# A change to a kernel

A Trainium2 kernel in raw Bass for eight cores. Each change is traced through the code before it is run; then its result is given, and at the end why.

## The inputs

From the reference program:

~~~python
D_MODEL = 2048
BATCH = 4
SEQ = 2048
DEPTH = 2
DEC_BATCH = 32
DEC_SEQ = 1
PAST_LEN = 16384
PAGE_SIZE = 128
N_HEADS = 16
KV_HEADS = 4
HEAD_DIM = 64
GROUP = N_HEADS // KV_HEADS
ATTN_W = N_HEADS * HEAD_DIM
KV_W = KV_HEADS * HEAD_DIM
WINDOW = 128
ATTN_SCALE = HEAD_DIM ** -0.5
NEG_INF = -1e30
N_BUCKETS = 32
MAX_DISTANCE = 128
CONV_W = D_MODEL // 4
CONV_K = 3
POOL_W = D_MODEL // 4
POOL_WINDOWS = (2, 4, 8, 16)
N_POOL_GROUPS = 4
POOL_GROUP = POOL_W // N_POOL_GROUPS
POOL_PREV = 15
IN_W = ATTN_W + 2 * KV_W + 3 * CONV_W + POOL_W
D_FF = 5632
DEEPNORM_ALPHA = (2 * DEPTH) ** 0.25
DEEPNORM_BETA = (8 * DEPTH) ** -0.25
LN_EPS = 1e-5
kernel_name = "hymba_swa_conv_pool_deepnorm_step"
def setup_inputs(seed: int = 0) -> dict:
    key = jax.random.key(seed)
    ks = jax.random.split(key, 24)
    nrm = lambda kk, shape, s=1.0: jax.random.normal(kk, shape, jnp.float32) * s
    wc = min(WINDOW, PAST_LEN)
    return {
        'x_prompt': nrm(ks[0], (BATCH, SEQ, D_MODEL)),
        'x_sample': nrm(ks[1], (DEC_BATCH, DEC_SEQ, D_MODEL)),
        'cache_k': nrm(ks[2], (DEPTH, DEC_BATCH, wc, KV_HEADS, HEAD_DIM)),
        'cache_v': nrm(ks[3], (DEPTH, DEC_BATCH, wc, KV_HEADS, HEAD_DIM)),
        'state_conv': nrm(ks[4], (DEPTH, DEC_BATCH, CONV_K - 1, CONV_W)),
        'state_pool': nrm(ks[5], (DEPTH, DEC_BATCH, POOL_PREV, POOL_W)),
        'state_ffn': nrm(ks[6], (DEPTH, DEC_BATCH, CONV_K - 1, 2 * D_FF)),
        'rel_table': nrm(ks[7], (N_BUCKETS, N_HEADS), 0.5),
        'w_in': nrm(ks[8], (DEPTH, D_MODEL, IN_W), D_MODEL ** -0.5),
        'conv_w': nrm(ks[9], (DEPTH, CONV_K, CONV_W), CONV_K ** -0.5),
        'pool_w': nrm(ks[10], (DEPTH, N_POOL_GROUPS, POOL_GROUP, POOL_GROUP), POOL_GROUP ** -0.5),
        'pool_scale': 1.0 + nrm(ks[11], (DEPTH, POOL_W), 0.1),
        'sinks': nrm(ks[12], (DEPTH, N_HEADS), 0.5),
        'w_o': nrm(ks[13], (DEPTH, D_MODEL, D_MODEL), D_MODEL ** -0.5 * DEEPNORM_BETA),
        'ln1_g': 1.0 + nrm(ks[14], (DEPTH, D_MODEL), 0.02),
        'ln1_b': nrm(ks[15], (DEPTH, D_MODEL), 0.02),
        'w_up': nrm(ks[16], (DEPTH, D_MODEL, 2 * D_FF), D_MODEL ** -0.5),
        'ffn_conv_w': nrm(ks[17], (DEPTH, CONV_K, 2 * D_FF), CONV_K ** -0.5),
        'w_down': nrm(ks[18], (DEPTH, D_FF, D_MODEL), D_FF ** -0.5 * DEEPNORM_BETA),
        'ln2_g': 1.0 + nrm(ks[19], (DEPTH, D_MODEL), 0.02),
        'ln2_b': nrm(ks[20], (DEPTH, D_MODEL), 0.02),
    }
~~~

## The kernel

This version passes the check below. Parts that the changes do not touch are left out, as marked.

~~~python
import collections
import contextlib
import math
import numpy as np
import concourse.bass as bass
import concourse.mybir as mybir
from concourse.bass_utils import run_bass_kernel_spmd
F32 = mybir.dt.float32
BF16 = mybir.dt.bfloat16
ALU = mybir.AluOpType
AF = mybir.ActivationFunctionType
AX = mybir.AxisListType
D = 2048
NCH = 16
SEQ = 2048
SHIFT = 34
NMS = (1024 + SHIFT, 1024 - SHIFT)
NS = 4
INW = 3584
DFF = 5632
NPAIR = DFF // 128
NFT = 2 * NPAIR
WIN = 128
ALPHA = 4.0 ** 0.25
SCALE = 64 ** -0.5
EPS = 1e-5
NEG = -1e30
ATTNW = 1024
JBS = [12, 12, 12, 8]
SLOTS = [list(range(0, 12)), [12, 13, 14, 15, 0, 1, 2, 3, 4, 5, 6, 7],
         [8, 9, 10, 11, 0, 1, 2, 3, 4, 5, 6, 7], [12, 13, 14, 15, 8, 9, 10, 11]]
Geo = collections.namedtuple("Geo", "H NM NP NT BASE XB GRP XLD KG")
def geometry(half):
    nm = NMS[half]
    h = 260 if half else 256
    nt = h + nm + NS
    if half:
        g0 = [(128, 512), (512, 896), (896, nt)]
        g1 = [(256, 512)] + g0[1:]
        return Geo(h, nm, h + nm, nt, 128, 0, [g0, g1], g0 + [(0, 128)], [[(0, 512)] + g0[1:], [(128, 512)] + g0[1:]])
    g = [(256, 640), (640, 1024), (1024, nt)]
    return Geo(h, nm, h + nm, nt, 256, 248, [g, g], g, [g, g])
GEO = (geometry(0), geometry(1))
XW = max(g.NT - g.BASE for g in GEO)
XTW = max(g.NT - g.XB for g in GEO)
XGW = [384, 384, max(g.NT - g.GRP[0][2][0] for g in GEO), 128]
NSLOT = 4
NFIRST = 4
class _Ins:
    __slots__ = ("eng", "fn", "deps", "dma", "sig", "val", "semi", "pos", "fsz")
    def __init__(self, eng, fn, dma):
        self.eng = eng
        self.fn = fn
        self.deps = set()
        self.dma = dma
        self.sig = False
        self.val = 0
        self.semi = -1
        self.pos = 0
        self.fsz = 0
class _Rec:
    def __getattr__(self, name):
        return lambda *a, **k: (name, a, k)
_REC = _Rec()
class Prog:
    ENGS = ("pe", "act", "dve", "pool", "sp")
    NDMA = 8
    def __init__(self, nc):
        self.nc = nc
        self.ins = []
        self.lastw = {}
        self.readers = {}
        self.dma_n = {e: 0 for e in self.ENGS}
        self.dma_hist = {e: [] for e in self.ENGS}
        self.npos = {e: 0 for e in self.ENGS}
    def add(self, eng, fn, reads=(), writes=(), dma=False):
        idx = len(self.ins)
        ins = _Ins(eng, fn(_REC), dma)
        psr = [r for r in reads if isinstance(r, tuple) and r[0] == "ps"]
        if psr:
            writes = list(writes) + psr
        for r in reads:
            w = self.lastw.get(r)
            if w is not None:
                ins.deps.add(w)
        for r in writes:
            w = self.lastw.get(r)
            if w is not None:
                ins.deps.add(w)
            rl = self.readers.get(r)
            if rl:
                ins.deps.update(rl)
        for r in reads:
            self.readers.setdefault(r, []).append(idx)
        for r in writes:
            self.lastw[r] = idx
            self.readers[r] = []
        if dma:
            n = self.dma_n[eng]
            self.dma_n[eng] = n + 1
            ins.semi = n % self.NDMA
            ins.val = 16 * (n // self.NDMA + 1)
            hist = self.dma_hist[eng]
            if n >= self.NDMA:
                ins.deps.add(hist[n - self.NDMA])
            hist.append(idx)
        ins.deps.discard(idx)
        ins.pos = self.npos[eng]
        self.npos[eng] += 1
        try:
            o_ = ins.fn[2].get("out")
            ins.fsz = o_.free_size() if o_ is not None else ins.fn[1][0].free_size()
        except Exception:
            ins.fsz = 0
        self.ins.append(ins)
        return idx
    def pe(self, fn, reads=(), writes=()):
        return self.add("pe", fn, reads, writes)
    def act(self, fn, reads=(), writes=()):
        return self.add("act", fn, reads, writes)
    def dve(self, fn, reads=(), writes=()):
        return self.add("dve", fn, reads, writes)
    def dma(self, eng, fn, reads=(), writes=()):
        return self.add(eng, fn, reads, writes, dma=True)
# ... lines 125 to 149 left out
    def self_hazard(self, ins, p):
        return ins.eng in ("dve", "act", "pool") and not p.dma and p.eng == ins.eng
    def run(self, engname, engobj, esem, dsem):
        waited = {}
# ... lines 154 to 179 left out
def emit(nc, flag, progs):
    ENGS = Prog.ENGS
    for p in progs:
        p.settle()
    with contextlib.ExitStack() as st:
        esem = {e: st.enter_context(nc.semaphore(f"es_{e}")) for e in ENGS}
        dsem = {e: [st.enter_context(nc.semaphore(f"ds_{e}{i}")) for i in range(Prog.NDMA)]
                for e in ENGS if any(p.dma_n[e] > 0 for p in progs)}
        block = st.enter_context(nc.Block())
        def both(name, eng):
            v = eng.value_load(flag, min_val=0, max_val=1)
            with eng.If(v == 0):
                progs[0].run(name, eng, esem, dsem)
            with eng.Else():
                progs[1].run(name, eng, esem, dsem)
        block.tensor(lambda e: both("pe", e))
        block.scalar(lambda e: both("act", e))
        block.vector(lambda e: both("dve", e))
        block.gpsimd(lambda e: both("pool", e))
        block.sync(lambda e: both("sp", e))
def fence(P, old, new):
    deps = []
    for o in old:
        w = P.lastw.get(o)
        if w is not None:
            deps.append(w)
        deps.extend(P.readers.get(o, ()))
    for n in new:
        P.readers.setdefault(n, []).extend(deps)
class Slabs:
    def __init__(self, P, tiles):
        self.P, self.tiles = P, tiles
        self.plan = []
        self.loaded = 0
        self.used = 0
        self.released = 0
    def load_next(self):
        i = self.loaded
        if i >= len(self.plan):
            return
        self.loaded += 1
        key, parts, nc_ = self.plan[i]
        t = self.tiles[i % NSLOT]
        for h, (ap, nk) in enumerate(parts):
            self.P.dma("pool", lambda e, t=t, ap=ap, h=h, nk=nk: e.dma_start(out=t[:, h * 2048:h * 2048 + nk * nc_], in_=ap),
                       writes=[("slab", i % NSLOT, h)])
    def get(self, key):
        i = self.used
        assert self.plan[i][0] == key, (self.plan[i][0], key)
        assert i < self.loaded
        self.used += 1
        _, parts, nc_ = self.plan[i]
        t = self.tiles[i % NSLOT]
        half = parts[0][1]
        def lhs(k, m):
            o = (k // half) * 2048 + (k % half) * nc_ + m * 128
            return t[:, o:o + 128], ("slab", i % NSLOT, k // half)
        def full(k):
            o = (k // half) * 2048 + (k % half) * nc_
            return t[:, o:o + nc_], ("slab", i % NSLOT, k // half)
        lhs.full = full
        return lhs
    def release(self):
        self.released += 1
        if self.loaded < self.released + NSLOT:
            self.load_next()
def build():
    nc = bass.Bass("TRN2", target_bir_lowering=False)
    def din(name, shape, dt=F32):
        return nc.dram_tensor(name, list(shape), dt, kind="ExternalInput").ap()
    def dout(name, shape):
        return nc.dram_tensor(name, list(shape), F32, kind="ExternalOutput").ap()
# ... lines 252 to 277 left out
    flag = nc.dram_tensor("flag", [1, 1], mybir.dt.int32, kind="ExternalInput").ap()
# ... lines 279 to 287 left out
    spill = nc.dram_tensor("spill", [128, NCH, XW], F32, kind="Internal").ap()
    st = contextlib.ExitStack()
    with st:
        def sb(name, shape, dt=F32):
            return st.enter_context(nc.sbuf_tensor(name, list(shape), dt))
# ... lines 293 to 296 left out
        SCW = 420
        NSCR = 6
# ... lines 299 to 320 left out
        rden = sb("rden", [128, 512])
        rstd_t = [sb(f"rstd{i}", [128, 384]) for i in range(2)]
        PSB = [st.enter_context(nc.psum_tensor(f"ps{i}", [128, 512], F32)) for i in range(8)]
        def program(half):
            geo = GEO[half]
            H, NP, NT, BASE, XB, GRP, XLD = geo.H, geo.NP, geo.NT, geo.BASE, geo.XB, geo.GRP, geo.XLD
            LB = (NT - 1) // 128
            P = Prog(nc)
            SM = Slabs(P, slab_t)
# ... lines 330 to 332 left out
            def overlay(names, shape, dt=F32):
# ... lines 334 to 345 left out
                v = v[:, 0:per]
                if len(shape) == 1:
                    return v
                letters = "abcdef"[:len(shape)]
                kw = {ch: s for ch, s in zip(letters, shape)}
                return v.rearrange("p (" + " ".join(letters) + ") -> p " + " ".join(letters), **kw)
# ... lines 352 to 365 left out
            NOV = 4
            NSA = NSCR + NOV
# ... lines 368 to 370 left out
            pst = overlay([("pst", g) for g in range(4)], [4, 75])
            ctr = {"ps": 0, "scr": 0, "scra": 0, "n": 0, "acc": 0.0, "ratio": 0.0, "ring": 4, "pool": (1, 3)}
            deferred = []
            side = []
            def ps_next():
                i = ctr["ps"] = (ctr["ps"] + 1) % ctr["ring"]
                return PSB[i], ("ps", i)
            def scr_next():
                i = ctr["scr"] % NSCR
                ctr["scr"] += 1
                return scr[i], ("scr", i)
            def scra_next():
                i = ctr["scra"] % NSA
                ctr["scra"] += 1
                return scra[i]
            def side_step():
                while side:
                    try:
                        next(side[0])
                        return
                    except StopIteration:
                        side.pop(0)
            def tick():
                ctr["n"] += 1
                while deferred and deferred[0][0] <= ctr["n"]:
                    deferred.pop(0)[1]()
                ctr["acc"] += ctr["ratio"]
                while ctr["acc"] >= 1.0:
                    ctr["acc"] -= 1.0
                    side_step()
            def drain():
                while side:
                    side_step()
                ctr["acc"] = 0.0
            def flush():
                while deferred:
                    deferred.pop(0)[1]()
            def defer(n, fn):
                deferred.append((ctr["n"] + n, fn))
                deferred.sort(key=lambda t: t[0])
            def blks(lo, hi):
                return range(lo // 128, (hi - 1) // 128 + 1)
            def Xr(c, lo, hi):
                return [("X", c, b) for b in blks(lo, hi)]
            def xTr(c, lo, hi):
                return [("xT", c, b) for b in blks(lo, hi)]
            def Hr(c, lo, hi):
                return [("H", c, b) for b in blks(lo, hi)]
            def Hap(c, lo, hi, p0=0, p1=128):
                return H_t[p0:p1, c, lo - BASE:hi - BASE]
            def xTap(c, lo, hi):
                return xT_t[:, c, lo - BASE:hi - BASE]
            def mm(ps, psr, sl, m, ks, rhs, lo, hi):
                nk = len(ks)
                for i, k in enumerate(ks):
                    lap, lres = sl(i, m)
                    rap, rres = rhs(k, lo, hi)
                    P.pe(lambda e, lap=lap, rap=rap, i=i: e.matmul(ps[:, 0:hi - lo], lhsT=lap, rhs=rap, start=(i == 0), stop=(i == nk - 1)),
                         reads=[lres] + rres, writes=[psr])
            def rhsX(k, lo, hi):
                return X_t[:, k, lo - XB:hi - XB], Xr(k, lo, hi)
            def rhsH(k, lo, hi):
                return Hap(k, lo, hi), Hr(k, lo, hi)
            K16 = list(range(16))
            def load(q, dst, src, res):
                P.dma(q, lambda e: e.dma_start(out=dst, in_=src), writes=res)
            def lnv(l, c, which):
                return lnp_s[:, c, l * 4 + which:l * 4 + which + 1]
            def lna(l, c, which):
                return lna_s[:, c, l * 4 + which:l * 4 + which + 1]
            TQ = [0, 1, 2, 3, 4, 5, 6, 7]
            for l in range(2):
                def wi(i):
                    return [(w_in[l, i, 0], 8), (w_in[l, i, 1], 8)]
# ... lines 445 to 465 left out
            def load_x(i, c0, c1):
                lo, hi = XLD[i]
                P.dma("pool", lambda e: e.dma_start(out=X_t[:, c0:c1, lo - XB:hi - XB], in_=xg[i][:, c0:c1, 0:hi - lo]),
                      writes=[r for c in range(c0, c1) for r in Xr(c, lo, hi)])
            for c in range(0, 16, 4):
# ... lines 471 to 496 left out
            def evict_q(t, ps, psr, lo, hi):
                P.act(lambda e: e.activation(out=Hap(t, lo, hi), in_=ps[:, 0:hi - lo], func=AF.Copy, scale=SCALE),
                      reads=[psr], writes=Hr(t, lo, hi))
            def q_tiles(sl, tiles, lo, hi):
                for i, t in enumerate(tiles):
                    ps, psr = ps_next()
                    mm(ps, psr, sl, i, K16, rhsX, lo, hi)
                    evict_q(t, ps, psr, lo, hi)
                    tick()
            HORD = [(2 * hf + jj, ab) for hf in range(2) for jj in range(2) for ab in range(2)]
            def attention(l):
                R0 = GRP[l][0][0]
                units = []
                for gp in range(2):
                    for q0 in range(R0, NP, 128):
                        units.append((gp, q0, min(128, NP - q0)))
                nu = len(units)
                def scores(u, hf):
                    gp, q0, nq = units[u]
# ... lines 516 to 554 left out
                    def cp(p1, o_ap, i_ap):
                        if ab == 0:
                            P.dve(lambda e: e.tensor_copy(out=o_ap, in_=i_ap), reads=[("ps", 6)], writes=[("PT", u % 2, ab)])
                        else:
                            P.act(lambda e: e.activation(out=o_ap, in_=i_ap, func=AF.Copy), reads=[("ps", 6)], writes=[("PT", u % 2, ab)])
# ... lines 560 to 584 left out
                def pv_out(u):
                    gp, q0, nq = units[u]
                    P.dve(lambda e: e.tensor_tensor(out=H_t[:, 4 * gp:4 * gp + 4, q0 - BASE:q0 - BASE + nq],
                                                    in0=PSB[7][:, 0:4 * nq].rearrange("p (j q) -> p j q", j=4),
                                                    in1=rden[:, 0:4 * nq].rearrange("p (j q) -> p j q", j=4), op=ALU.mult),
                          reads=[("ps", 7), "rden"], writes=[r for j in range(4) for r in Hr(4 * gp + j, q0, q0 + nq)])
# ... lines 591 to 717 left out
            def pool_tile(l, g, sl, mi):
# ... lines 719 to 721 left out
                for gi, (glo, hi) in enumerate(GRP[l]):
# ... lines 723 to 743 left out
                    lvl = 0
                    while sh < wsz:
                        nxt, nxtr = bufs[lvl % 2]
                        ext2 = ext - sh
                        P.add("pool", lambda e, nxt=nxt, cur=cur, ext2=ext2, sh=sh: e.tensor_tensor(
                            out=nxt[:, o - ext2:o + m], in0=cur[:, o - ext2:o + m], in1=cur[:, o - ext2 - sh:o + m - sh], op=ALU.add),
                            reads=[curr], writes=[nxtr])
# ... lines 751 to 753 left out
                    if not half and a == H:
                        oo = o + H - a
                        P.add("pool", lambda e, cur=cur: e.tensor_tensor(out=cur[:, oo:oo + 16], in0=cur[:, oo:oo + 16], in1=prat[:, g * 16:(g + 1) * 16], op=ALU.mult),
                              reads=["prat", curr], writes=[curr])
                    def fin(cur=cur, curr=curr, a0=a0, a0r=a0r, a=a, m=m, o=o):
                        P.dve(lambda e: e.scalar_tensor_tensor(out=Hap(12 + g, a, a + m), in0=cur[:, o:o + m], scalar=1.0 / wsz, in1=a0[:, o:o + m],
                                                               op0=ALU.mult, op1=ALU.subtract), reads=[curr, a0r], writes=Hr(12 + g, a, a + m))
                    def fin2(a=a, m=m):
                        ps2, ps2r = ps_next()
                        P.pe(lambda e: e.matmul(ps2[:, 0:m], lhsT=pw_s[:, l * 4 + g, :], rhs=Hap(12 + g, a, a + m), start=True, stop=True),
                             reads=["pw"] + Hr(12 + g, a, a + m), writes=[ps2r])
                        P.act(lambda e: e.activation(out=Hap(12 + g, a, a + m), in_=ps2[:, 0:m], func=AF.Copy, scale=psc_s[:, g, l:l + 1]),
                              reads=[ps2r, "psc"], writes=Hr(12 + g, a, a + m))
                    if hi != NT:
                        defer(2, fin)
                        defer(4, fin2)
                    tick()
                    if hi == NT:
                        so = 16 + NP - lo
                        P.dve(lambda e: e.tensor_copy(out=pst[:, g, 0:15], in_=a0[:, so - 15:so]), reads=[a0r], writes=[("pst", g)])
                        pv_ = pst[:, g, 15:75].rearrange("p (s r) -> p s r", r=15)
                        sv = stp[:, l, g, :].rearrange("p (s r) -> p s r", r=15)
                        P.dve(lambda e: e.tensor_copy(out=pv_[:, :, 0:14], in_=sv[:, :, 1:15]), reads=["stp"], writes=[("pst", g)])
                        P.dve(lambda e: e.tensor_copy(out=pv_[:, :, 14], in_=a0[:, so:so + 4]), reads=[a0r], writes=[("pst", g)])
                        ws_ = small[:, 72 + 4 * (g % 2):76 + 4 * (g % 2)]
                        wsr = ("sm2", g % 2)
                        P.dve(lambda e: e.tensor_reduce(out=ws_, in_=sv[:, :, (0 if wsz == 16 else 16 - wsz):15], axis=AX.X, op=ALU.add),
                              reads=["stp"], writes=[wsr])
                        P.dve(lambda e: e.tensor_tensor(out=ws_, in0=ws_, in1=a0[:, so:so + 4], op=ALU.add), reads=[a0r, wsr], writes=[wsr])
                        def fin3(a=a, m=m):
                            fin2(a, m + 4)
                        def fin1(fin=fin, a0=a0, a0r=a0r, a=a, m=m, so=so, ws_=ws_, wsr=wsr):
                            fin()
                            P.dve(lambda e: e.scalar_tensor_tensor(out=Hap(12 + g, NP, NT), in0=ws_, scalar=1.0 / wsz, in1=a0[:, so:so + 4], op0=ALU.mult, op1=ALU.subtract),
                                  reads=[a0r, wsr], writes=Hr(12 + g, NP, NT))
                        defer(2, fin1)
                        defer(4, fin3)
            def hscr(slot, n):
                return H_t[:, slot, :].bitcast(F32)[:, 0:n], Hr(slot, BASE, NT)
            def ln_tiles(which, gi, n):
                return hscr((14 if which == 0 else 6) + gi % 2, n) + (rstd_t[gi % 2][:, 0:n], [("rstd", gi % 2)])
            def ln_stats(l, which, gi, lag, final):
                lo, hi = GRP[l][gi]
                n = hi - lo
                bm = 4 + 2 * (gi % 2)
                bs = bm + 1
                s1, s1r, rstd, rr = ln_tiles(which, gi, n)
                while lag:
                    lag.pop(0)()
                P.pe(lambda e: e.matmul(PSB[bm][:, 0:n], lhsT=oned_f[:, :], rhs=s1, start=True, stop=True),
                     reads=s1r + ["oned_f"], writes=[("ps", bm)])
                P.act(lambda e: e.activation(out=rstd, in_=PSB[bm][:, 0:n], func=AF.Square), reads=[("ps", bm)], writes=rr)
                P.dve(lambda e: e.tensor_tensor(out=rstd, in0=PSB[bs][:, 0:n], in1=rstd, op=ALU.subtract), reads=[("ps", bs)] + rr, writes=rr)
                P.act(lambda e: e.activation(out=rstd, in_=rstd, func=AF.Ln, bias=eps_t[:, 0:1]), reads=rr + ["eps"], writes=rr)
                P.act(lambda e: e.activation(out=rstd, in_=rstd, func=AF.Exp, scale=-0.5), reads=rr, writes=rr)
                P.act(lambda e: e.activation(out=PSB[bs][:, 0:n], in_=rstd, func=AF.Copy), reads=rr, writes=[("ps", bs)])
                side.append(ln_norm(l, which, gi, final))
            def ln_norm(l, which, gi, final):
                lo, hi = GRP[l][gi]
                n = hi - lo
                bm = 4 + 2 * (gi % 2)
                bs = bm + 1
                _, _, rstd, rr = ln_tiles(which, gi, n)
                def sub(c):
                    P.dve(lambda e: e.tensor_tensor(out=xTap(c, lo, hi), in0=xTap(c, lo, hi), in1=PSB[bm][:, 0:n], op=ALU.subtract),
                          reads=[("ps", bm)] + xTr(c, lo, hi), writes=xTr(c, lo, hi))
                def mul(c, pool):
                    if pool:
                        P.add("pool", lambda e: e.tensor_tensor(out=xTap(c, lo, hi), in0=xTap(c, lo, hi), in1=rstd, op=ALU.mult),
                              reads=rr + xTr(c, lo, hi), writes=xTr(c, lo, hi))
                    else:
                        P.dve(lambda e: e.tensor_tensor(out=xTap(c, lo, hi), in0=xTap(c, lo, hi), in1=PSB[bs][:, 0:n], op=ALU.mult),
                              reads=[("ps", bs)] + xTr(c, lo, hi), writes=xTr(c, lo, hi))
                def aff(c):
                    if final:
                        P.act(lambda e: e.activation(out=xTap(c, lo, hi), in_=xTap(c, lo, hi), func=AF.Identity, scale=lnv(l, c, which), bias=lnv(l, c, which + 1)),
                              reads=["lnp"] + xTr(c, lo, hi), writes=xTr(c, lo, hi))
                    else:
                        P.act(lambda e: e.activation(out=X_t[:, c, lo - XB:hi - XB], in_=xTap(c, lo, hi), func=AF.Identity, scale=lnv(l, c, which), bias=lnv(l, c, which + 1)),
                              reads=["lnp"] + xTr(c, lo, hi), writes=Xr(c, lo, hi))
                sub(0)
                affq = []
                for c in range(16):
                    if c + 1 < 16:
                        sub(c + 1)
                    mul(c, c % 4 in ctr["pool"])
                    affq.append(c)
                    if len(affq) > 2:
                        aff(affq.pop(0))
                    if final and c % 4 == 3 and c > 3:
                        store_y(c // 4 - 1, lo, hi)
                    yield
                while affq:
                    aff(affq.pop(0))
                if final:
                    store_y(3, lo, hi)
                elif which == 2:
                    a = max(lo, GRP[1][0][0])
                    P.dma("sp", lambda e: e.dma_start(out=spill[:, :, a - BASE:hi - BASE], in_=xT_t[:, :, a - BASE:hi - BASE]),
                          reads=[r for c in range(16) for r in xTr(c, a, hi)], writes=[("spill", b) for b in blks(a, hi)])
            def store_y(q, lo, hi):
                a = max(lo, H)
                P.dma("sp", lambda e: e.dma_start(out=yT[:, 4 * q:4 * q + 4, a - H:hi - H], in_=xT_t[:, 4 * q:4 * q + 4, a - BASE:hi - BASE]),
                      reads=[r for c in range(4 * q, 4 * q + 4) for r in xTr(c, a, hi)], writes=[("o_y", lo, q)])
            def dense_ln(l, which, keys, ks, evac, final):
                sls = [SM.get(k) for k in keys]
                ng = len(GRP[l])
                ctr["pool"] = (1,)
                for gi, (lo, hi) in enumerate(GRP[l]):
                    n = hi - lo
                    bs = 5 + 2 * (gi % 2)
                    s1, s1r, _, _ = ln_tiles(which, gi, n)
                    ctr["ratio"] = (0.0, 1.2, 0.7)[gi]
                    lag = []
                    for m in range(16):
                        if m == 1:
                            drain()
                        ps, psr = ps_next()
                        mm(ps, psr, sls[m // 4], m % 4, ks, rhsH, lo, hi)
                        if gi == ng - 1 and m % 4 == 3:
                            SM.release()
                        evac(m, ps, psr, lo, hi)
                        sq, sqr = scr_next()
                        sqb = sq[:, :].bitcast(BF16)
                        P.act(lambda e, sqb=sqb, m=m, lo=lo, hi=hi, n=n: e.activation(out=sqb[:, 0:n], in_=xTap(m, lo, hi), func=AF.Square),
                              reads=xTr(m, lo, hi), writes=[sqr])
                        def ssm(sqb=sqb, sqr=sqr, m=m, n=n, bs=bs, lo=lo, hi=hi, s1=s1, s1r=s1r):
                            P.pe(lambda e: e.matmul(PSB[bs][:, 0:n], lhsT=oned_b[:, :], rhs=sqb[:, 0:n], start=(m == 0), stop=(m == 15)),
                                 reads=[sqr, "oned_b"], writes=[("ps", bs)])
                            if m == 1:
                                P.add("pool", lambda e: e.tensor_tensor(out=s1, in0=xTap(0, lo, hi), in1=xTap(1, lo, hi), op=ALU.add),
                                      reads=xTr(0, lo, hi) + xTr(1, lo, hi), writes=s1r)
                            elif m > 1:
                                P.add("pool", lambda e: e.tensor_tensor(out=s1, in0=s1, in1=xTap(m, lo, hi), op=ALU.add),
                                      reads=s1r + xTr(m, lo, hi), writes=s1r)
                        lag.append(ssm)
                        if len(lag) > 2:
                            lag.pop(0)()
                        tick()
                    if final and gi == ng - 1:
                        ctr["pool"] = (1, 3)
                        while side:
                            side_step()
                        ln_stats(l, which, gi, lag, final)
                    else:
                        defer(3, lambda gi=gi, lag=lag: ln_stats(l, which, gi, lag, final))
            def up(l, b, jj, sl, gi):
                pair = sum(JBS[:b]) + jj
                slot = SLOTS[b][jj]
                lo, hi = GRP[l][gi]
                glo = lo - 2
                m = min(hi, NP) - lo
                cvp = []
                for hv in range(2):
                    tix = pair + hv * NPAIR
                    fw = [fcw_s[:, tix, l * 3 + k:l * 3 + k + 1] for k in range(3)]
                    ps, psr = ps_next()
                    mm(ps, psr, sl, hv, K16, rhsX, glo, hi)
                    cvt, cvr = scr_next()
                    P.act(lambda e, cvt=cvt, ps=ps, fw=fw: e.activation(out=cvt[:, 0:m], in_=ps[:, 0:m], func=AF.Copy, scale=fw[0]),
                          reads=[psr, "fcw"], writes=[cvr])
                    for k in (1, 2):
                        P.dve(lambda e, cvt=cvt, ps=ps, fw=fw, k=k: e.scalar_tensor_tensor(
                            out=cvt[:, 0:m], in0=ps[:, k:k + m], scalar=fw[k], in1=cvt[:, 0:m], op0=ALU.mult, op1=ALU.add),
                            reads=[psr, "fcw", cvr], writes=[cvr])
                    if hi == NT:
                        so = NP - glo
                        fi = jj + hv * JBS[b]
                        P.act(lambda e, ps=ps, so=so, fi=fi: e.activation(out=fst[b % 2][:, fi, 0:6], in_=ps[:, so - 2:so + 4], func=AF.Copy),
                              reads=[psr], writes=[("fst", b % 2, fi)])
                    cvp.append((cvt, cvr))
                    tick()
                (cg, cgr), (cv_, cvr) = cvp
                P.act(lambda e: e.activation(out=cg[:, 0:m], in_=cg[:, 0:m], func=AF.Silu), reads=[cgr], writes=[cgr])
                P.dve(lambda e: e.tensor_tensor(out=Hap(slot, lo, lo + m), in0=cg[:, 0:m], in1=cv_[:, 0:m], op=ALU.mult),
                      reads=[cgr, cvr], writes=Hr(slot, lo, lo + m))
            def sample_ffn(l, b):
                JB = JBS[b]
                p0 = sum(JBS[:b])
                f_ = fst[b % 2]
                st_, str_ = scr_next()
                cs = st_[:, 0:96].rearrange("p (h t s) -> p h t s", h=2, s=4)
                t2 = st_[:, 128:224].rearrange("p (h t s) -> p h t s", h=2, s=4)
                fres = [("fst", b % 2, i) for i in range(2 * JB)]
                for hv in range(2):
                    t0 = p0 + hv * NPAIR
                    sv = stf[:, t0:t0 + JB, :].rearrange("p t (s r) -> p t r s", r=2)
                    wv = [fcw_s[:, t0:t0 + JB, l * 3 + k:l * 3 + k + 1].to_broadcast([128, JB, 4]) for k in range(3)]
                    us = f_[:, hv * JB:(hv + 1) * JB, 2:6]
                    c_ = cs[:, hv, 0:JB]
                    t_ = t2[:, hv, 0:JB]
                    P.dve(lambda e, c_=c_, sv=sv, wv=wv: e.tensor_tensor(out=c_, in0=sv[:, :, 0, :], in1=wv[0], op=ALU.mult), reads=["stf", "fcw"], writes=[str_])
                    P.dve(lambda e, t_=t_, sv=sv, wv=wv: e.tensor_tensor(out=t_, in0=sv[:, :, 1, :], in1=wv[1], op=ALU.mult), reads=["stf", "fcw"], writes=[str_])
                    P.dve(lambda e, c_=c_, t_=t_: e.tensor_tensor(out=c_, in0=c_, in1=t_, op=ALU.add), reads=[str_], writes=[str_])
                    P.dve(lambda e, t_=t_, us=us, wv=wv: e.tensor_tensor(out=t_, in0=us, in1=wv[2], op=ALU.mult), reads=fres + ["fcw"], writes=[str_])
                    P.dve(lambda e, c_=c_, t_=t_: e.tensor_tensor(out=c_, in0=c_, in1=t_, op=ALU.add), reads=[str_], writes=[str_])
                P.act(lambda e: e.activation(out=cs[:, 0, 0:JB], in_=cs[:, 0, 0:JB], func=AF.Silu), reads=[str_], writes=[str_])
                s0 = 0
                while s0 < JB:
                    s1 = s0
                    while s1 + 1 < JB and SLOTS[b][s1 + 1] == SLOTS[b][s1] + 1:
                        s1 += 1
                    a = SLOTS[b][s0]
                    nn = s1 - s0 + 1
                    P.dve(lambda e, s0=s0, nn=nn, a=a: e.tensor_tensor(out=H_t[:, a:a + nn, NP - BASE:NT - BASE], in0=cs[:, 0, s0:s0 + nn],
                                                                       in1=cs[:, 1, s0:s0 + nn], op=ALU.mult),
                          reads=[str_], writes=[r for c in range(a, a + nn) for r in Hr(c, NP, NT)])
                    s0 = s1 + 1
                P.dma("sp", lambda e: e.dma_start(out=ffnT[l, b, :, 0:2 * JB, :], in_=f_[:, 0:2 * JB, :]), reads=fres, writes=[("o_ffnT", l, b)])
            def layer(l):
                R0 = GRP[l][0][0]
                G = GRP[l]
                allov = [r for it in ov_items for r in it[2]]
                allxT = [("xT", c, b) for c in range(16) for b in range(1, 11)]
                def aux_loads():
                    gate = Xr(15, *XLD[-1]) if l == 0 else []
                    def gload(dst, src, res):
                        P.dma("sp", lambda e: e.dma_start(out=dst, in_=src), reads=gate, writes=res)
                    gload(Gt[:, 0:8, :], gtab[:, 0:8, :], [("G", 0)])
                    gload(dtab[0:64, :], dtab_d, ["dtab"])
                    if not half:
# ... lines 975 to 977 left out
                        P.dve(lambda e: e.memset(V0t[:, 1, :], 0.0), writes=[("V0", 1)])
                    load("pool", kcT[:, :, :, :], ckT[l], [("kcT", s) for s in range(NS)])
                    load("pool", veff[:, :, :], cvk[l], [("veff", s) for s in range(NS)])
                    P.dve(lambda e: e.memset(onerow[:, :], 1.0), writes=["onerow"])
                    if l == 0:
                        load("pool", pw_s[:, :, :], pool_w, ["pw"])
                        gload(cw_s[:, :, :], conv_w, ["cw"])
                        gload(psc_s[:, :, :], pool_scale, ["psc"])
                        gload(stc[:, :, :, :], s_conv, ["stc"])
                        gload(stp[:, :, :, :], s_pool, ["stp"])
                    gload(Gt[:, 8:16, :], gtab[:, 8:16, :], [("G", 1)])
                    if l == 0:
                        gload(lnp_s[:, :, :], lnp, ["lnp"])
                        gload(fcw_s[:, :, :], ffn_cw, ["fcw"])
                nfirst = 2 if l == 0 else 4
                qs = [SM.get(("in", l, i)) for i in range(nfirst)]
                for gi, (lo, hi) in enumerate(G):
                    if gi == 1:
                        while len(side) > 1:
                            side_step()
                    if gi == 2:
                        drain()
                        if l == 1:
                            fence(P, allxT, allov)
                    for i in range(nfirst):
                        q_tiles(qs[i], (2 * i, 2 * i + 1), lo, hi)
                        if gi == 2:
                            SM.release()
                aux_loads()
                KG = geo.KG[l]
                slk = SM.get(("in", l, 4))
                for c in range(2):
                    for lo, hi in KG:
                        n = hi - lo
                        ps, psr = ps_next()
                        mm(ps, psr, slk, c, K16, rhsX, lo, hi)
                        kr = [("K", c, b) for b in blks(lo, hi)]
                        if hi == NT:
                            kt, ktr = scr_next()
                            P.act(lambda e, kt=kt, ps=ps, n=n: e.activation(out=kt[:, 0:132], in_=ps[:, n - 132:n], func=AF.Copy), reads=[psr], writes=[ktr])
                            P.dma("sp", lambda e, kt=kt, c=c: e.dma_start(out=kpT[l, c], in_=kt[:, 0:132]), reads=[ktr], writes=[("o_kp", l, c)])
                        P.act(lambda e, ps=ps, lo=lo, hi=hi, n=n, c=c: e.activation(out=Kt[:, c, lo:hi], in_=ps[:, 0:n], func=AF.Copy),
                              reads=[psr], writes=kr)
# ... lines 1021 to 1026 left out
                for b in range(KG[0][0] // 128, LB + 1):
# ... lines 1028 to 1042 left out
                    if b < LB:
                        P.add("pool", lambda e, b=b: e.tensor_copy(out=V0t[:, b, :], in_=Vt[:, b, :]), reads=[("V", b)], writes=[("V0", b)])
                        P.add("pool", lambda e, b=b: e.memset(V0t[0:1, b, :], 0.0), writes=[("V0", b)])
                    tick()
                SM.release()
                ctr["ring"] = 3
                for s in range(NS):
                    P.dma("sp", lambda e, s=s: e.dma_start(out=veff[0:1, s, :], in_=Vt[NP % 128 + s:NP % 128 + s + 1, LB, :]), reads=[("V", LB)], writes=[("veff", s)])
                side.append(attention(l))
                nun = 2 * len(range(R0, NP, 128)) * 4 + 14
                nsteps = 0.85 * ((12 if l == 0 else 0) + 36 + 12)
                ctr["ratio"] = nun / nsteps
                def conv_pair(j):
                    i0 = 6 + 3 * (j // 2)
                    slA = SM.get(("in", l, i0))
                    slB = SM.get(("in", l, i0 + 1))
                    conv_tile(l, j, slA, slB, 0)
                    SM.release()
                    maybe_reload()
                    slC = SM.get(("in", l, i0 + 2))
                    conv_tile(l, j + 1, slC, slB, 1)
                    SM.release()
                    SM.release()
# ... lines 1066 to 1075 left out
                def reload(c):
                    b0, b1 = c * XW * 4, (c + 1) * XW * 4
                    old = [r for (o0, o1, rs) in ov_items if o0 < b1 and o1 > b0 for r in rs]
                    fence(P, old, xTr(c, R0, NT) + ([("xT", c, 1)] if R0 > 128 else []))
                    src = (xr if l == 0 else spill)[:, c, R0 - BASE:NT - BASE]
                    P.dma("sp", lambda e: e.dma_start(out=xTap(c, R0, NT), in_=src), reads=([("spill", b) for b in blks(R0, NT)] if l == 1 else []),
                          writes=xTr(c, R0, NT))
                    reloaded.append(c)
                def maybe_reload():
                    if not side:
                        while len(reloaded) < SCRA0 // (XW * 4):
                            reload(len(reloaded))
                def pool_pair(i):
                    sl = SM.get(("in", l, 12 + i))
                    for t in range(2):
                        pool_tile(l, 2 * i + t, sl, t)
                        maybe_reload()
                    SM.release()
# ... lines 1094 to 1096 left out
                conv_pair(2)
                drain()
                ctr["ratio"] = 0.0
                flush()
                maybe_reload()
                P.dma("sp", lambda e: e.dma_start(out=convT[l], in_=cst[:, :, :]), reads=[("cst", j) for j in range(4)], writes=[("o_conv", l)])
                P.dma("sp", lambda e: e.dma_start(out=poolT[l], in_=pst[:, :, :]), reads=[("pst", g) for g in range(4)], writes=[("o_pool", l)])
                while len(reloaded) < 16:
                    reload(len(reloaded))
                ctr["ring"] = 4
                for i in range(4):
                    sl = SM.get(("o", l, 1, i))
# ... lines 1109 to 1114 left out
                            P.dve(lambda e, ps=ps, lo=lo, hi=hi, m=m, sc=sc: e.scalar_tensor_tensor(
                                out=xTap(m, lo, hi), in0=xTap(m, lo, hi), scalar=sc, in1=ps[:, 0:hi - lo], op0=ALU.mult, op1=ALU.add),
                                reads=[psr, "lna"] + xTr(m, lo, hi), writes=xTr(m, lo, hi))
                            tick()
                    SM.release()
                P.dma("sp", lambda e: e.dma_start(out=stf[:, :, :], in_=s_ffn[l]), writes=["stf"])
                def ev_wo2(m, ps, psr, lo, hi):
                    if l == 0:
                        P.dve(lambda e: e.tensor_tensor(out=xTap(m, lo, hi), in0=xTap(m, lo, hi), in1=ps[:, 0:hi - lo], op=ALU.add),
                              reads=[psr] + xTr(m, lo, hi), writes=xTr(m, lo, hi))
                    else:
                        P.dve(lambda e: e.scalar_tensor_tensor(out=xTap(m, lo, hi), in0=ps[:, 0:hi - lo], scalar=lna(0, m, 3), in1=xTap(m, lo, hi),
                                                               op0=ALU.add, op1=ALU.add), reads=[psr, "lna"] + xTr(m, lo, hi), writes=xTr(m, lo, hi))
                dense_ln(l, 0, [("o", l, 0, i) for i in range(4)], list(range(8)), ev_wo2, False)
                pr = 0
                ahead = 0
                for b in range(4):
                    jj = ahead
                    if b == 0:
                        sls = [SM.get(("up", l, p)) for p in range(NFIRST)]
                        ctr["ratio"] = 1.9
                        ctr["pool"] = (0, 1, 3)
                        for gi in range(3):
                            if gi == 1:
                                while len(side) > 1:
                                    side_step()
                                ctr["ratio"] = 2.0
                            if gi == 2:
                                drain()
                                ctr["ratio"] = 0.0
                            for p in range(NFIRST):
                                up(l, 0, p, sls[p], gi)
                                if gi == 2:
                                    SM.release()
                        jj = NFIRST
                    for p in range(jj, JBS[b]):
                        sl = SM.get(("up", l, pr + p))
                        for gi in range(3):
                            up(l, b, p, sl, gi)
                        SM.release()
                    sample_ffn(l, b)
                    ahead = 0
                    if b < 3:
                        for p in range(2):
                            sl = SM.get(("up", l, pr + JBS[b] + p))
                            for gi in range(3):
                                up(l, b + 1, p, sl, gi)
                            SM.release()
                        ahead = 2
                        for i in range(8):
                            sl = SM.get(("dn", l, b, i))
                            for mi in range(2):
                                m = 2 * i + mi
                                for lo, hi in G:
                                    ps, psr = ps_next()
                                    mm(ps, psr, sl, mi, SLOTS[b], rhsH, lo, hi)
                                    if b == 0:
                                        P.dve(lambda e, ps=ps, lo=lo, hi=hi, m=m: e.scalar_tensor_tensor(
                                            out=xTap(m, lo, hi), in0=xTap(m, lo, hi), scalar=lna(l, m, 0), in1=ps[:, 0:hi - lo], op0=ALU.mult, op1=ALU.add),
                                            reads=[psr, "lna"] + xTr(m, lo, hi), writes=xTr(m, lo, hi))
                                    elif b == 1:
# ... lines 1176 to 1191 left out
                def ev_dn(m, ps, psr, lo, hi):
                    P.dve(lambda e: e.tensor_tensor(out=xTap(m, lo, hi), in0=xTap(m, lo, hi), in1=ps[:, 0:hi - lo], op=ALU.add),
                          reads=[psr] + xTr(m, lo, hi), writes=xTr(m, lo, hi))
                dense_ln(l, 2, [("dl", l, i) for i in range(4)], SLOTS[3], ev_dn, l == 1)
                ctr["ratio"] = 1.5
                ctr["pool"] = (1, 3)
                if l == 1:
                    drain()
            layer(0)
            layer(1)
# ... lines 1202 to 1205 left out
def _t5_bucket_np(n):
    n = np.asarray(n)
    max_exact = 16
    nf = np.maximum(n, 1).astype(np.float32)
    large = max_exact + (np.log(nf / np.float32(max_exact)) / np.float32(math.log(128 / max_exact))
                         * np.float32(32 - max_exact)).astype(np.int32)
    large = np.minimum(large, 31)
    return np.where(n < max_exact, n, large)
_CACHE = {}
def make_in_maps(x_prompt, x_sample, cache_k, cache_v, state_conv, state_pool, state_ffn,
# ... lines 1216 to 1237 left out
    def slabs(w, groups, kparts):
        out = []
        for tiles in groups:
            cols = np.concatenate([np.arange(t * 128, t * 128 + 128) for t in tiles])
            parts = []
            for ks in kparts:
                t = np.stack([w[k * 128:k * 128 + 128][:, cols] for k in ks], 1)
                parts.append(t.reshape(128, -1))
            out.append(np.stack(parts, 0))
        return np.stack(out, 0)
    def chan(a):
        return np.ascontiguousarray(a.reshape(a.shape[0], -1, 128).transpose(2, 1, 0))
# ... lines 1250 to 1258 left out
    GB, GC, HH, PI = 12, 16, 20, 24
# ... lines 1260 to 1283 left out
    def padded(a, w):
        out = np.zeros(a.shape[:2] + (w,), np.float32)
        out[:, :, 0:a.shape[2]] = a
        return out
    in_maps = []
    for c in range(8):
# ... lines 1290 to 1319 left out
        for i, w in enumerate(XGW):
            lo, hi = geo.XLD[i] if i < len(geo.XLD) else (0, 0)
            m[f"xg{i}"] = padded(xt[:, :, lo:hi], w)
        in_maps.append(m)
# ... lines 1324 to 1374 left out
def kernel(**inputs):
    if "nc" not in _CACHE:
        _CACHE["nc"] = build()
    nc = _CACHE["nc"]
    in_maps = make_in_maps(**inputs)
    res = run_bass_kernel_spmd(nc, in_maps, core_ids=list(range(8)))
    return assemble(res.results)
~~~

## The check

Each version is built for the chip and then run in the instruction-level simulator with its race detector on. The run must end, and the outputs must be finite and agree with the reference within bounds. A version can fail by a data race, a semaphore race, a deadlock, NaN or inf, wrong values, a read of memory that it has not written, or a refusal by the build. The simulator fills memory that was never written with NaN and refuses most reads of bytes that still belong to an earlier tile.

## Change 1, to the kernel above

~~~diff
--- before.py
+++ after.py
@@ -791,12 +791,12 @@
             def hscr(slot, n):
                 return H_t[:, slot, :].bitcast(F32)[:, 0:n], Hr(slot, BASE, NT)
             def ln_tiles(which, gi, n):
-                return hscr((14 if which == 0 else 6) + gi % 2, n) + (rstd_t[gi % 2][:, 0:n], [("rstd", gi % 2)])
+                return hscr((14 if which == 0 else 6) + gi % 2, n) + (hscr(12 if which == 0 else 0, n) if gi == 0 else (rstd_t[gi % 2][:, 0:n], [("rstd", gi % 2)]))
             def ln_stats(l, which, gi, lag, final):
                 lo, hi = GRP[l][gi]
                 n = hi - lo
-                bm = 4 + 2 * (gi % 2)
-                bs = bm + 1
+                bm = (4, 6, 4)[gi]
+                bs = (5, 7, 3)[gi]
                 s1, s1r, rstd, rr = ln_tiles(which, gi, n)
                 while lag:
                     lag.pop(0)()
@@ -811,8 +811,8 @@
             def ln_norm(l, which, gi, final):
                 lo, hi = GRP[l][gi]
                 n = hi - lo
-                bm = 4 + 2 * (gi % 2)
-                bs = bm + 1
+                bm = (4, 6, 4)[gi]
+                bs = (5, 7, 3)[gi]
                 _, _, rstd, rr = ln_tiles(which, gi, n)
                 def sub(c):
                     P.dve(lambda e: e.tensor_tensor(out=xTap(c, lo, hi), in0=xTap(c, lo, hi), in1=PSB[bm][:, 0:n], op=ALU.subtract),
@@ -858,16 +858,16 @@
             def dense_ln(l, which, keys, ks, evac, final):
                 sls = [SM.get(k) for k in keys]
                 ng = len(GRP[l])
-                ctr["pool"] = (1,)
+                ctr["pool"] = (1, 3)
                 for gi, (lo, hi) in enumerate(GRP[l]):
                     n = hi - lo
-                    bs = 5 + 2 * (gi % 2)
+                    bs = (5, 7, 3)[gi]
+                    if gi == 2:
+                        ctr["ring"] = 3
                     s1, s1r, _, _ = ln_tiles(which, gi, n)
-                    ctr["ratio"] = (0.0, 1.2, 0.7)[gi]
+                    ctr["ratio"] = (0.0, 0.85, 0.95)[gi]
                     lag = []
                     for m in range(16):
-                        if m == 1:
-                            drain()
                         ps, psr = ps_next()
                         mm(ps, psr, sls[m // 4], m % 4, ks, rhsH, lo, hi)
                         if gi == ng - 1 and m % 4 == 3:
@@ -887,16 +887,16 @@
                                 P.add("pool", lambda e: e.tensor_tensor(out=s1, in0=s1, in1=xTap(m, lo, hi), op=ALU.add),
                                       reads=s1r + xTr(m, lo, hi), writes=s1r)
                         lag.append(ssm)
-                        if len(lag) > 2:
+                        if len(lag) > 3:
                             lag.pop(0)()
                         tick()
+                    if gi == ng - 1:
+                        while len(side) > 1:
+                            side_step()
                     if final and gi == ng - 1:
-                        ctr["pool"] = (1, 3)
-                        while side:
-                            side_step()
                         ln_stats(l, which, gi, lag, final)
                     else:
-                        defer(3, lambda gi=gi, lag=lag: ln_stats(l, which, gi, lag, final))
+                        defer(5, lambda gi=gi, lag=lag: ln_stats(l, which, gi, lag, final))
             def up(l, b, jj, sl, gi):
                 pair = sum(JBS[:b]) + jj
                 slot = SLOTS[b][jj]
@@ -997,6 +997,7 @@
                             side_step()
                     if gi == 2:
                         drain()
+                        ctr["ring"] = 4
                         if l == 1:
                             fence(P, allxT, allov)
                     for i in range(nfirst):
@@ -1132,16 +1133,17 @@
                     jj = ahead
                     if b == 0:
                         sls = [SM.get(("up", l, p)) for p in range(NFIRST)]
-                        ctr["ratio"] = 1.9
+                        ctr["ratio"] = 1.6
                         ctr["pool"] = (0, 1, 3)
                         for gi in range(3):
                             if gi == 1:
                                 while len(side) > 1:
                                     side_step()
-                                ctr["ratio"] = 2.0
+                                ctr["ratio"] = 1.7
                             if gi == 2:
                                 drain()
                                 ctr["ratio"] = 0.0
+                                ctr["ring"] = 4
                             for p in range(NFIRST):
                                 up(l, 0, p, sls[p], gi)
                                 if gi == 2:
@@ -1152,7 +1154,10 @@
                         for gi in range(3):
                             up(l, b, p, sl, gi)
                         SM.release()
-                    sample_ffn(l, b)
+                    if b < 3:
+                        sample_ffn(l, b)
+                    else:
+                        defer(8, lambda: sample_ffn(l, 3))
                     ahead = 0
                     if b < 3:
                         for p in range(2):
~~~

### Trace

**Step 1. The diff, hunk by hunk.**
- `ln_tiles`: rstd for gi 0 moves from `rstd_t[0]` to H slot 12 (which 0) or slot 0 (which 2), viewed as F32.
- `ln_stats`, `ln_norm`: banks bm = 4, 6, 4 and bs = 5, 7, 3 (the old bs was 5, 7, 5).
- `dense_ln` head: pool set (1, 3), bs table, ring 3 at gi 2, ratios 0.85 and 0.95, and the `drain()` at m == 1 removed.
- `dense_ln` tail: lag depth 2 becomes 3, the side list is reduced to one entry after the last group, and the `ln_stats` defer goes from 3 to 5.
- `layer`: ring 4 is restored after the drain at gi 2 of the q loop and of the first up loop. Ratios are 1.6 and 1.7.
- `sample_ffn(l, 3)` is deferred by 8 ticks.

**Step 2. The rstd tile in H.** H slots hold bf16, and `tCap`-style group 0 is at most 384 fp32, which is 768 bf16 columns. Half 0 has NT = 256 + 1058 + 4 = 1318 and half 1 has 1254, so rows of about XW = 1126 columns hold it. (`tCap` is no name in the code; the tile is reached through `hscr`.) Is slot 12 live for which 0? The dense product uses `list(range(8))`, while slots 8 to 15 went into the earlier `("o", l, 1, i)` pass. For which 2, `SLOTS[3]` is 12 to 15 and 8 to 11, so slot 0 is free. The resources come from `Hr(slot, BASE, NT)`, which covers every block, so ordering is recorded. Pool and ACT reach it in SBUF, which is legal.

**Step 3. Does norm 0 finish before its tile is reused?** `ln_norm` yields 16 times. Stats 0 fires at tick 5 of gi 1. Ticks 5 to 16 at 0.85 give about 10 steps, and gi 2 gives the rest by about tick 7 or 8. Norm 1 joins at tick 5 of gi 2. `while len(side) > 1` therefore leaves only norm 1, with norm 0 complete. The q tile 0 of layer 1 overwrites slot 0 only after that.

**Step 4. Banks.** At gi 2 `ctr["ring"] = 3` makes `ps_next` return 0, 1 or 2. A previous value of 3 gives (3+1)%3 = 1. Bank 3 is then used only by the squares of gi 2 and by the `ln_stats` and `ln_norm` of gi 2. Its last evacuation in gi 1 is recorded as the last writer of `("ps", 3)`, since `add` counts a PSUM read as a write too, so the first `start` matmul waits for it. Bank 4 is written again in `ln_stats` for gi 2, after norm 0 by step 3. The ring returns to 4 only after `drain()` in both consumers. No bank conflict is found.

**Step 5. Order of the next consumers.** The first up loop has 4 pairs and 2 ticks a pair, so 8 ticks pass in gi 0. Stats 2 fires at tick 5, before the gi 1 reduction, and by that reduction norm 1 is finished. By the `drain()` at gi 2 norm 2 is finished. The q loop of layer 1 also has 8 ticks in gi 0. Does q overwrite s1 in H slot 6 before stats 2 reads it? Tick 5 follows the eviction of tile 4, and tile 6 is evicted just before tick 7, so s1 is read in time.

**Step 6. The deferred sample FFN.** It fires at tick 8 of gi 0 of `dense_ln`. It writes columns NP to NT of slots 8 to 15, which only gi 2 reads. It takes one scratch tile and consumes it at once. Squares pending there number 3, so six tiles suffice.

**Step 7. Lag depth and defer against the scratch ring.** Each m takes `sq, sqr = scr_next()`, and `i = ctr["scr"] % NSCR` with `NSCR = 6`. The matmul that reads the square is not emitted until its `ssm` is popped.
- Old code: 2 squares stay pending at the end of a group, and stats fires on the third tick of the next one, after 3 more allocations. That is 5 tiles of 6.
- New code: at m = 15 the append makes 4 and one pop leaves m = 13, 14, 15. Call their slots s, s+1, s+2. Stats fires at the fifth tick.

In the next group m = 0, 1, 2 take s+3, s+4, s+5. Then m = 3 takes s+6 = s, and m = 4 takes s+1. Their Square activations are emitted before tick 5. Only then does `while lag: lag.pop(0)()` emit the matmuls for squares 13 and 14. Eight live tiles are asked of six.

**Step 8. Does the dependency tracker save the data?** `P.act(... writes=[sqr])` looks up only readers already recorded. The readers of squares 13 and 14 do not exist yet. The later matmul records `lastw` of `("scr", s)`, which is the overwrite, and waits for that. Everything is ordered, so no race arises, but the contents are those of the wrong tile. Nothing in `scr_next` checks a pending closure.

**Step 9. What is read between groups.** From gi 0 to gi 1, and from gi 1 to gi 2, the replaced data are squares of another group's tokens, also bf16. The sum of squares is finite but wrong in two of sixteen chunks. That alone might be a small error.

**Step 10. What is read after gi 2 of which 0.** Stats 2 is deferred into the first up loop. There every `up` takes `cvt, cvr = scr_next()` once per tick:
- p = 0 takes s+3 and s+4 (ticks 1, 2).
- p = 1 takes s+5 and s (ticks 3, 4).
- p = 2, hv = 0 takes s+1 (tick 5, fires stats).

The tile `cvt[:, 0:m]` is written as F32: an ACT scale from PSUM and two DVE multiply-adds. The late `ssm` reads the same bytes through `sq[:, :].bitcast(BF16)`, columns 0 to 294 in half 0, or 358 in half 1. Every fp32 word yields two bf16 values, and the low half is arbitrary mantissa bits read as sign, exponent and mantissa.

**Step 11. Size of the result.** An arbitrary 16-bit pattern has exponent 255 about once in 256. Half 0 reads 147 low halves in each of 128 partitions, per tile, about 18,800 patterns, so dozens are inf or NaN. Many others are near 1e30 in magnitude, of either sign. The matmul with `oned_b` sums over partitions into bank 3. `rstd` then becomes bank 3 minus mean squared, followed by `AF.Ln`. A NaN or a negative argument gives no finite normaliser. `mul` and `aff` carry it into X of group 2, which `up` reads.

**Step 12. Remaining places.** After which 2 of layer 0, the q tiles allocate no scratch, so that transition is safe. The final group emits stats at once, with no allocation between. The bodies of `settle` and `run` are left out. They cannot restore bytes, since the emission order already fixes which tile is read.

**Step 13. Weighing.** The banks, H tiles and the deferred sample FFN close. The scratch ring overrun is certain on every schedule. It first makes slightly wrong variances at gi 0 of layer 0, then fp32 bits read as bf16 at gi 2, which should bring NaN or inf into the statistics. The forecast is NaN or inf, with plain wrong values as the weaker alternative.

Verdict before the run: it produces NaN or inf (chance of passing: 4 in 100).

### Result

The version produced NaN or inf.

~~~text
NonfiniteError: scr1 has 75 nan elements, 0.1992984693877551%
~~~

## Trying a fix

Steps 7 and 10 found this: `scr1` is a reused scratch tile. By Step 10's 294 columns, 75 NaN is 0.1993% of 128 × 294 bf16 elements. The pending squares must be read before a seventh `scr_next()`, so by the third tick; statistics can stay at the fifth.

~~~diff
--- before.py
+++ after.py
@@ -897,4 +897,5 @@
                         ln_stats(l, which, gi, lag, final)
                     else:
+                        defer(3, lambda lag=lag: [lag.pop(0)() for _ in range(len(lag))])
                         defer(5, lambda gi=gi, lag=lag: ln_stats(l, which, gi, lag, final))
             def up(l, b, jj, sl, gi):
~~~

Three pending squares plus three allocations of the next group or of `up` make exactly six tiles, and the third tick emits the three readers before the seventh allocation. The later write then finds them recorded and waits. `ln_stats` meets an empty `lag` at tick 5, so its banks, tiles and order stay as traced. The margin is zero tiles, but no printed path allocates more than one per tick there. A fault hidden in left-out lines is the remaining risk. Chance of passing: 88 in 100.

The patched version passed the check.

The pass confirms that reading the last three squares by the third tick suffices, with `len(lag) > 3` and `defer(5, ...)` kept. It does not show that exactly six tiles is the limit, and the patched version was not run on a chip. The patch cures the fault: those matmuls now take the right squares. It gives up only two ticks of slack for them; the check found no other fault.

## Why change 1 failed

The code gives the rule: `add` records a reader only when it is emitted, so a reader must be emitted before the next write to its tile is emitted. An overwrite emitted first precedes the read in the program itself, and a chip would read the same wrong bytes (not run). Before the change, 2 pending squares and 3 ticks asked for 5 of the `NSCR = 6` tiles.

The trace in hindsight. Step 7 decided it, and step 10 followed the overrun to F32 bytes read as BF16. "Eight live tiles are asked of six" in step 7 is loose: the eight are the tiles handed out from square 13 up to tick 5, which is more than one turn of the ring, and the readers of some of them (those of squares m = 0 and 1 of the next group, or of the `cvt` tiles of p = 0 and 1 in `up`) are already emitted by tick 5. `scr_next()` rotates regardless, so the count of allocations is what matters.

The message bears out step 10's width and step 11's "dozens": of 128 × 147 = 18816 low halves, 1 in 256, about 73, has exponent 255. It leaves step 9 untested, since groups 0 and 1 of half 0 are 384 columns wide. The NaN was reported in the scratch tile itself, so the later path through `AF.Ln` in step 11 was not needed.

Step 12 rightly noted that emission order fixes the tile. Steps 2 to 6, which closed the banks, H tiles and the deferred `sample_ffn`, are consistent with the patched version, which keeps all of those.

To carry over. When a change lengthens a lag or defers emission of a reader, count pending tiles plus allocations made before the reader is emitted against the ring size, including the allocations of the next phase and their dtype.
